# A change to a kernel

A Trainium2 kernel in raw Bass. Each change is traced through the code before it is run; then its result is given, and at the end why.

## The inputs

From the reference program:

~~~python
D_MODEL = 1024
BATCH = 1
SEQ = 256
DEPTH = 2
N_MIXERS = 2
PLE_DIM = 256
FFN_HIDDEN = ((8 * D_MODEL // 3 + 255) // 256) * 256
DA_HEADS = 8
DA_HEAD_DIM = D_MODEL // (2 * DA_HEADS)
Q_BLOCK = 128
NA_HEADS = 16
NA_HEAD_DIM = D_MODEL // NA_HEADS
GRID_W = 64
NA_KR = 8
NA_KC = 16
NORM_EPS = 1e-6
SUBLN_EPS = 1e-5
N_HEADS = 16
HEAD_DIM = D_MODEL // N_HEADS
HD = N_HEADS * HEAD_DIM
D_FF = ((8 * D_MODEL + 3 * 256 - 1) // (3 * 256)) * 256
BLOCK_Q = 128
N_A = DEPTH // 2
N_B = DEPTH - N_A
EPS = 1e-6
_drawn_inputs = setup_inputs
def setup_inputs(seed=0):
    out = dict(first_inputs(seed))
    for name, value in second_inputs(seed + 1).items():
        if name != "x":
            out[name + "_2"] = value
    return out
def setup_inputs(seed=0):
    import zlib
    import numpy as np
    out = dict(_drawn_inputs(seed))
    spreads = {}
    factors = {'norm_ple': 5.791,
     'da_lambda_k1': 8.0,
     'da_lambda_q2': 8.0,
     'na_b_qkv': 3.836,
     'attn_norm_g_2': 2.789,
     'shared_norm_g_2': 3.397,
     'shared_b_f_2': 5.372,
     'shared_k_norm_g_2': 8.0,
     'fox_q_norm_g_2': 8.0,
     'ple_norm_g_2': 8.0}
    for name, (base, spread) in spreads.items():
        noise = np.random.default_rng([zlib.crc32(name.encode()), seed]).standard_normal(out[name].shape)
        drawn = base * np.exp(spread * noise) if base else spread * noise
        out[name] = __import__('jax').numpy.asarray(drawn.astype(out[name].dtype))
    for name, factor in factors.items():
        out[name] = (out[name] * factor).astype(out[name].dtype)
    return out
~~~

## The kernel

This version passes the check below. Parts that the changes do not touch are left out, as marked.

~~~python
from contextlib import ExitStack
import math
import concourse.bass as bass
from concourse import mybir
F32 = mybir.dt.float32
F32R = mybir.dt.float32r
BF16 = mybir.dt.bfloat16
ALU = mybir.AluOpType
ACT = mybir.ActivationFunctionType
AX_X = mybir.AxisListType.X
P = 128
S = 256
T = S // P
D = 1024
KB = D // P
F = 2816
GC_COLS = 256
NG = F // GC_COLS
PD = 256
HG = 4
L_DA, L_NA, L_SB, L_FX = range(4)
LAYERS = 4
SCALE = 0.125
# ... lines 24 to 28 left out
RING = 6
# ... lines 30 to 37 left out
QK_UNITS, V_UNITS = KB // 2, KB // 4
GROUP_UNITS = QK_UNITS + V_UNITS
U_WO = U_QKV + HG * GROUP_UNITS
# ... lines 41 to 43 left out
U_FFN = U_GU0 + 4
U_DOWN_LAST = U_FFN + 6 * (NG - 1)
U_PROJ = U_DOWN_LAST + 2
U_GATE = U_PROJ + 2
UNITS = U_GATE + KB
G_WO, G_DOWN, G_GATE, GROUPS = 4, 5, 6, 7
def outs(b, L, g):
    if b < 2:
        return GROUPS * L + g
    return (GROUPS - HG // 2) * L + (g // 2 if g < G_WO else g - HG // 2)
def count(labels):
    return {x: n + 1 for n, x in enumerate(labels)}
PE_STEPS = {
    L_DA: [["evacqk"], ["turnqk"], ["scores0"], ["scores1"], [], ["turnp0"], ["pv0", "turnp1"], ["pv1*"], ["turno*"]],
    L_NA: [["evacqk"], ["turnqk"], ["scores0"], ["scores1"], [], ["turnp0"], ["turnp1"], ["pvt*"]],
    L_SB: [["evacqk"], ["turnqk"], ["scores0"], ["scores1"], [], ["turnp0"], ["turnp1"], ["pvt*"]],
    L_FX: [["evacqk"], [], ["turnqk"], ["scores0"], ["scores1"], ["turnp0"], ["turnp1"], ["pvt*"]],
}
ACT_STEPS = {
    L_DA: [["evacqk"], ["turnqk"], [], ["exp0"], ["exp1"], ["turnp0"], ["pv0", "turnp1"], ["pv1*"], ["turno*"]],
    L_NA: [["evacqk"], ["turnqk"], [], ["exp0"], ["exp1"], ["turnp0"], ["turnp1"], ["pvt*"]],
    L_SB: [["evacqk"], ["turnqk"], [], ["exp0"], ["exp1"], ["turnp0"], ["turnp1"], ["pvt*"]],
# ... lines 66 to 76 stand in the diff
V_WAITS = {L_DA: {"pv0": 8, "pv1": 9, "turno": 10}, L_NA: {"pvt": 8}, L_SB: {"pvt": 8}, L_FX: {"pvt": 8}}
def steps(tables, L, s, behind=False):
    found = []
    for j in range(HG)[::-1]:
        r = s - GROUP_UNITS * j - QK_UNITS
        if L == L_FX and j == 0 and r > 0:
            r = r if r == 1 else r - 1 if r > 2 else -1
        if 0 <= r < len(tables[L]) + 2:
# ... lines 85 to 88 left out
            for name in names:
                late = name.endswith("+") or name.endswith("*") and j < HG - 1
                if late == behind:
                    found.append((name.rstrip("+*"), j))
    return found
def keys(L, t):
    return P if L >= L_SB and t == 0 else S
def split_scores(L):
    return L < L_SB
def p_blocks(L, t):
    n = keys(L, t) // P
# ... lines 100 to 105 stand in the diff
def turn_events():
    ev = []
    for L in range(LAYERS):
        for s in range(UNITS):
            for n, first in enumerate((0, U_GU0, U_GATE - 1)):
                if s in (first, first + 1) and (L, n) != (0, 0):
# ... lines 112 to 119 stand in the diff
                    ev += [("p", L, j, t, n) for n in range(len(p_blocks(L, t)) // 4)]
                elif name in ("pv0", "pv1"):
                    ev.append(("pv", L, j, int(name[-1])))
                elif name in ("turno", "pvt"):
                    ev.append(("o", L, j))
            if U_FFN <= s < U_DOWN_LAST and (s - U_FFN) % 6 == 1:
                ev += [("g", L, (s - U_FFN) // 6, t) for t in range(T)]
            if s == U_DOWN_LAST - 1:
                ev += [("g", L, NG - 1, t) for t in range(T)]
    return ev
EV_LIST = turn_events()
EV = {x: n for n, x in enumerate(EV_LIST)}
SPLIT = count([x for x in EV_LIST if x[0] in ("x", "o", "g") or x[0] == "qk" and split_scores(x[1])])
NORMS = [(L, n) for L in range(2) for n in range(3)] + [(1, 3)] + [(L, n) for L in range(2, 4) for n in range(3)]
NORM = count(NORMS)
# ... lines 135 to 138 left out
GAIN_SHARED, GAIN_SUB, GAIN_K, GAIN_Q, GAIN_FINAL, GAIN_ROWS = 96, 104, 105, 106, 107, 115
# ... lines 140 to 162 left out
def build(nc, a, out):
    ctx = ExitStack()
    with ctx:
        def sb(name, shape, dt=F32):
            return ctx.enter_context(nc.sbuf_tensor(name, shape, dt))
        def ps(name, shape):
            return ctx.enter_context(nc.psum_tensor(name, shape, F32))
        def sem(name):
            return ctx.enter_context(nc.semaphore(name))
        raw = sb("raw", [P, RING, 1024])
        whi = sb("whi", [P, RING, 1024], F32R)
        wlo = sb("wlo", [P, RING, 1024], F32R)
        h = sb("h", [P, T, D])
        xhi = sb("xhi", [P, KB, S], F32R)
        xlo = sb("xlo", [P, KB, S], F32R)
# ... lines 178 to 181 left out
        qklo = split_qg
# ... lines 183 to 185 left out
        qkv = sb("qkv", [P, 2, T, 768])
        qkT = sb("qkT", [P, 4, S], F32R)
        z = sb("z", [P, T, 1024])
        aT = sb("aT", [P, T, 1024])
        bias = sb("bias", [P, T, HG, 1024])
        x_t = aT[:, :, :].rearrange("p t c -> p (t c)").rearrange("p (k s) -> p k s", s=S)
        o = sb("o", [P, T, 256])
        nab = sb("nab", [P, 2, 768])
        fin_gain = sb("fin_gain", [P, D])
# ... lines 195 to 203 stand in the diff
        mx = sb("mx", [P, T, 4])
        sums = sb("sums", [P, T, 4])
        rsum = sb("rsum", [P, T, 4])
        lamc = sb("lamc", [P, T, 2])
        ss_o = sb("ss_o", [P, T, 2])
        r_o = sb("r_o", [P, T, 2])
        ss_h = sb("ss_h", [P, T, 8])
        r_h = sb("r_h", [P, T, 8])
# ... lines 212 to 229 left out
        rpb_dram = nc.dram_tensor("rpb_scratch", (120, 2, RPB_ROW), F32, kind="Internal").ap()
        nfc_dram = nc.dram_tensor("nfc_scratch", (16, S), F32, kind="Internal").ap()
        acc = [ps(f"acc{b}", [P, 512]) for b in range(4)]
        sc = ps("sc", [P, 2, 512])
        tb = [ps(f"turn{b}", [P, 512]) for b in range(2)]
        weights_in = [sem(f"weights_in{i}") for i in range(RING)]
        iota_ready, dist_ready = sem("iota_ready"), sem("dist_ready")
        part_in = [sem(f"part_in{i}") for i in range(4)]
        hi_done, lo_done, unit_done = sem("hi_done"), sem("lo_done"), sem("unit_done")
        acc_done = sem("acc_done")
        bank_out = [sem(f"bank_out{b}") for b in range(4)]
# ... lines 241 to 246 stand in the diff
        turn_out = [sem(f"turn_out{b}") for b in range(2)]
        x_in, nab_in = [sem(f"x_in{t}") for t in range(T)], [sem(f"nab_in{i}") for i in range(2)]
        x_t_in, x_t_hi, x_t_lo = [sem(f"x_t_in{b}") for b in range(QK_UNITS)], sem("x_t_hi"), sem("x_t_lo")
        gains_in, side_in, misc_in = sem("gains_in"), sem("side_in"), sem("misc_in")
        side_hi, side_lo, lam_loaded = sem("side_hi"), sem("side_lo"), sem("lam_loaded")
        gains_ready = sem("gains_ready")
        consts, zero_ready = sem("consts"), sem("zero_ready")
        scaled_ready = sem("scaled_ready")
        ss_ready, rstd_ready, fin_ready = sem("ss_ready"), sem("rstd_ready"), sem("fin_ready")
        scores_done, z_ready, mx_ready, e_ready = (sem("scores_done"), sem("z_ready"), sem("mx_ready"),
                                                   sem("e_ready"))
        p_ready = sem("p_ready")
        a_ready, sp_ready, arg_ready = sem("a_ready"), sem("sp_ready"), sem("arg_ready")
        so_ready, ro_ready = sem("so_ready"), sem("ro_ready")
        rpb_load, rpb_store = sem("rpb_load"), sem("rpb_store")
        bias_ready, rpb_in = sem("bias_ready"), sem("rpb_in")
        sq_ready, sh_ready, rh_ready = sem("sq_ready"), sem("sh_ready"), sem("rh_ready")
        lam_dot, lam_exp = sem("lam_dot"), sem("lam_exp")
        wf_g, wf_hi, wf_ready = sem("wf_g"), sem("wf_hi"), sem("wf_ready")
        f_ready, f_sp, nfc_ready, nfc_store, nfc_load = (sem("f_ready"), sem("f_sp"), sem("nfc_ready"),
                                                         sem("nfc_store"), [sem(f"nfc_load{j}") for j in range(HG)])
        act_link, dve_link, pool_link = sem("act_link"), sem("dve_link"), sem("pool_link")
        out_stored = sem("out_stored")
        def acc_wait(eng, L, g, b, last):
            jobs = HG + HG // 2
            if g < HG:
                done, own = g + (g + b // 2) // 2 + 1, b % 2 == 0
            else:
                done, own = jobs + 3 * (g - HG) + b + 1, b < 3
            if own:
                eng.wait_ge(acc_done, (jobs + 3 * (GROUPS - HG)) * L + done)
            else:
                eng.wait_ge(unit_done, UNITS * L + last + 1)
        def wait_out(eng, e):
            eng.wait_ge(turn_out[e % 2], e // 2 + 1)
        def rs(L, n, t):
# ... lines 283 to 296 left out
        def _(sp):
# ... lines 298 to 317 left out
            def gu_parts(L, u, b, c0):
                gate, up, at = gate_up(L)
                dst = raw[:, u % RING, :].rearrange("p (k s c) -> p s k c", k=2, s=2)
                parts = []
                for sx, (w, off) in enumerate(((gate, 0), (up, at))):
                    src = w[2 * b * P:(2 * b + 2) * P, bass.ds(c0 + off, GC_COLS)]
                    parts.append((dst[:, sx], src.rearrange("(k p) c -> p k c", p=P), 1))
                return parts
            for L in range(LAYERS):
                base = UNITS * L
                v_w = v_cols[L]
                for s in range(U_QKV, U_WO):
# ... lines 330 to 341 left out
                    else:
                        w, at = v_w
                        kb, c = 2 * (b - QK_UNITS) + V_UNITS * 2 * (j % 2), at + j // 2 * 512
# ... lines 345 to 355 left out
                with sp.Fori(0, NG - 1) as i:
# ... lines 357 to 359 left out
                    for b in range(2):
                        u = base + U_FFN + 4 + b
                        src = down_w[L].rearrange("(g k p) c -> g k p c", k=2, p=P)[bass.ds(i, 1), b]
                        load(u, [(raw[:, u % RING, :], src.rearrange("g p c -> p (g c)"), 2)], i)
                def proj_parts(u, half):
                    dst = raw[:, u % RING, :].rearrange("p (k c) -> p k c", k=2)
# ... lines 366 to 382 left out
        def _(pool):
            links = [0]
            def link(ins):
                links[0] += 1
                ins.then_inc(pool_link, 1)
                pool.wait_ge(pool_link, links[0])
# ... lines 389 to 395 left out
            def alibi(j):
                pool.wait_ge(dist_ready, T)
                for blk in range(2):
                    slope = 2.0 ** -(2 * j + blk + 1)
                    for t in range(T):
                        for par in range(2):
                            at = par * 512 + blk * 256
                            last = pool.tensor_scalar(bias[:, t, j, at:at + S], dist[:, t, :], -slope, 1.0 / SCALE,
# ... lines 404 to 436 left out
            def load_nab(j):
                src = a["na_b_qkv"].rearrange("a (s c) -> a s c", s=3)[:, :, j * 256:j * 256 + 256]
# ... lines 439 to 461 left out
            def rpb_gather(t, r2, j):
                for par in range(2):
                    src = bass.AP(tensor=rpb_dram.tensor,
                                  offset=((4 * j + par) * 15 + 7 - 2 * t - r2) * RPB_ROW + 15 - 63,
                                  ap=[[1, 64], [2 * 15 * RPB_ROW, 2], [1, 256]])
                    dst = bias[64 * r2:64 * r2 + 64, t, j, par * 512:par * 512 + 512]
                    pool.dma_start(dst.rearrange("p (x c) -> p x c", x=2), src).then_inc(rpb_in, 16)
            def rpb_window(t, j):
                for par in range(2):
                    b = bias[:, t, j, par * 512:par * 512 + 512].rearrange("p (r c) -> p r c", c=64)
                    last = pool.tensor_tensor(b, b, window[:, ::-1].unsqueeze(1).to_broadcast([P, 8, 64]), ALU.add)
                return last
            alibi(0)
            for L in range(LAYERS):
# ... lines 476 to 506 left out
                if L == L_DA:
# ... lines 508 to 510 left out
                    for n, (t, j) in enumerate(pieces):
# ... lines 512 to 515 left out
                        last = rpb_window(t, j)
# ... lines 517 to 521 left out
        def _(act):
            links = [0]
            def link(ins):
                links[0] += 1
                ins.then_inc(act_link, 1)
                act.wait_ge(act_link, links[0])
# ... lines 528 to 533 left out
            def split(u, parts, turns=0):
                act.wait_ge(weights_in[u % RING], turns * 32 + landed(u))
                if not isinstance(turns, int) or u >= RING:
                    act.wait_ge(unit_done, turns * 6 + (u - RING + 1))
                for c0, c1, g in parts:
                    scale = 1.0 if g is None else gain[:, g:g + 1]
                    ins = act.activation(whi[:, u % RING, c0:c1], raw[:, u % RING, c0:c1], ACT.Copy, scale=scale)
                ins.then_inc(hi_done, 1)
            def split_first(u):
                for k in range(2):
                    g = GAIN_MIX[0] + 2 * u + k
                    act.wait_ge(part_in[2 * u + k], 16)
                    act.activation(whi[:, u, 512 * k:512 * k + 512], raw[:, u, 512 * k:512 * k + 512], ACT.Copy,
                                   scale=gain[:, g:g + 1]).then_inc(hi_done, 1)
# ... lines 548 to 560 left out
            def turn_x(L, n, quarters):
                for q in quarters:
                    hf, t = halves(q)
                    e = EV[("x", L, n, q)]
                    act.wait_ge(turned, e + 1)
                    act.activation(xhi[:, 4 * hf:4 * hf + 4, t * P:(t + 1) * P],
                                   tb[e % 2][:, :].rearrange("p (k c) -> p k c", k=4), ACT.Copy).then_inc(turn_hi, 1)
            def attention(L, name, j):
                t = int(name[-1]) if name[-1] in "01" else 0
                B = j % 2
# ... lines 571 to 577 stand in the diff
                            acc_wait(act, L, j, t, GROUP_UNITS * j + QK_UNITS - 1)
                            act.activation(nab[:, t, 0:512], acc[t][:, :], ACT.Square).then_inc(sq_ready, 1)
                        return
                    act.wait_ge(rstd_ready, NORM[(L, 0)])
                    for t in range(T):
# ... lines 583 to 588 stand in the diff
                    for t in range(T):
                        e = EV[("qk", L, j, t)]
                        act.wait_ge(turned, e + 1)
                        src = tb[e % 2][:, :].rearrange("p (k c) -> p k c", k=4)
                        dst = qkT[:, :, t * P:(t + 1) * P]
                        if split_scores(L):
                            act.activation(dst, src, ACT.Copy).then_inc(turn_hi, 1)
                            continue
                        dst = qk32[:, :, t * P:(t + 1) * P]
                        if L == L_FX:
                            act.activation(dst[:, 0:2], src[:, 0:2], ACT.Copy, scale=gain[:, GAIN_Q:GAIN_Q + 1])
                            ins = act.activation(dst[:, 2:4], src[:, 2:4], ACT.Copy,
                                                 scale=gain[:, GAIN_K:GAIN_K + 1])
                        else:
                            ins = act.activation(dst, src, ACT.Copy)
                        ins.then_inc(turn_out[e % 2], 1)
                elif name.startswith("exp"):
                    if L == L_SB:
# ... lines 607 to 609 left out
                        act.activation(zt, zt, ACT.Sigmoid).then_inc(sp_ready, 1)
                    else:
# ... lines 612 to 615 left out
                        for x in range(4):
                            ins = act.activation(zt[:, x, :], zt[:, x, :], ACT.Exp, bias=mx[:, t, x:x + 1],
                                                 scale=-1.0, accum_out=sums[:, t, x:x + 1])
                        ins.then_inc(e_ready, 1)
                elif name.startswith("turnp"):
                    e = EV[("p", L, j, t, 0)]
                    act.wait_ge(turned, e + 1)
                    dst = aT[:, t, 0:512]
                    if kk == P:
                        dst = aT[:, t, :].rearrange("p (x k c) -> p x k c", k=2, c=P)[:, :, 0, :]
# ... lines 626 to 658 left out
            for L in range(LAYERS):
# ... lines 660 to 754 left out
                for q in range(4):
                    hf, t = halves(q)
                    acc_wait(act, L, G_GATE, q, UNITS - 1)
                    act.activation(aT[:, t, hf * 512:hf * 512 + 512], acc[q][:, :], ACT.Sigmoid,
                                   scale=rs(L, 2, t)).then_inc(gate_sig, 1)
# ... lines 760 to 762 left out
        def _(dve):
            links = [0]
            def link(ins):
                links[0] += 1
                ins.then_inc(dve_link, 1)
                dve.wait_ge(dve_link, links[0])
            def split(u, parts, turns=0):
                dve.wait_ge(hi_done, turns * 6 + splits(u))
                for c0, c1, g in parts:
                    w, hi, lo = (x[:, u % RING, c0:c1] for x in (raw, whi, wlo))
                    if g is None:
                        ins = dve.tensor_tensor(lo, w, hi.bitcast(F32), ALU.subtract)
                    else:
                        ins = dve.scalar_tensor_tensor(out=lo, in0=w, scalar=gain[:, g:g + 1],
# ... lines 777 to 799 left out
            def add_to_h(L, g, last, quarters):
                for q in quarters:
                    hf, t = halves(q)
                    acc_wait(dve, L, g, q, last)
                    hq = h[:, t, hf * 512:hf * 512 + 512]
                    dve.tensor_tensor(hq, acc[q][:, :], hq, ALU.add).then_inc(bank_out[q], 1)
            def gated_side(L, quarters):
                for q in quarters:
# ... lines 808 to 811 left out
                    dve.tensor_tensor(aT[:, t, c], aT[:, t, c], z[:, t, c], ALU.mult).then_inc(gated, 1)
                    dve.wait_ge(gated, 4 * L + q + 1)
                    dve.tensor_tensor(h[:, t, c], h[:, t, c], aT[:, t, c], ALU.add).then_inc(bank_out[q], 1)
            def final_scaled():
                for q in range(4):
                    dve.wait_ge(bank_out[q], outs(q, 2, 0))
                for t in range(T):
                    dve.tensor_tensor(aT[:, t, :], h[:, t, :], fin_gain[:, :], ALU.mult).then_inc(scaled_ready, 1)
            def final_norm():
                dve.wait_ge(rstd_ready, NORM[(1, 3)])
                dve.wait_ge(turned, EV[("x", 2, 0, 3)] + 1)
                for t in range(T):
                    dve.scalar_tensor_tensor(out=h[:, t, :], in0=h[:, t, :], scalar=rs(1, 3, t),
                                             in1=fin_gain[:, :], op0=ALU.mult, op1=ALU.mult).then_inc(fin_ready, 1)
            def scores(L, j, t):
                kk = keys(L, t)
                zt = z[:, t, :].rearrange("p (x c) -> p x c", c=S)[:, :, 0:kk]
                src = sc[:, :, :].rearrange("p q (b c) -> p (q b) c", c=S)[:, :, 0:kk]
                if L == L_DA:
                    dve.wait_ge(bias_ready, j + 1)
                elif L in (L_NA, L_SB):
                    dve.wait_ge(bias_ready, HG + T)
                elif L == L_FX:
                    dve.wait_ge(bias_ready, HG + T + j + 1)
# ... lines 836 to 842 stand in the diff
                    add, to, prod = bias[:, t, j, x * S:x * S + kk], zt[:, x, :], src[:, x, :]
                    if L == L_NA:
                        add, to, prod = (y.rearrange("p (r c) -> p r c", c=64) for y in (add, to, prod))
                        add = add[:, :, ::-1]
                    ins = dve.tensor_tensor_reduce(out=to, in0=prod, in1=add, scale=-SCALE, scalar=3e38, op0=ALU.add,
                                                   op1=ALU.min, accum_out=mx[:, t, x:x + 1])
                ins.then_inc(z_ready, 1)
                if L == L_FX:
# ... lines 851 to 853 left out
                    dve.tensor_tensor(mx[:, t, :], mx[:, t, :], fq, ALU.subtract).then_inc(mx_ready, 1)
            def after_exp(L, j, t):
                kk = keys(L, t)
                if L == L_SB:
                    zt = z[:, t, :].rearrange("p (x c) -> p x c", c=S)[:, :, 0:kk]
# ... lines 859 to 870 left out
                if L == L_DA:
                    link(dve.tensor_scalar(lamc[:, t, :], rsum[:, t, 2:4], lam[:, 1:2], None, ALU.mult))
                    for b in range(2):
                        e0, e1 = (z[:, t, q * 512 + b * 256:q * 512 + b * 256 + 256] for q in range(2))
                        link(dve.tensor_scalar(e1, e1, lamc[:, t, b:b + 1], None, ALU.mult))
                        ins = dve.scalar_tensor_tensor(out=e0, in0=e0, scalar=rsum[:, t, b:b + 1], in1=e1,
                                                       op0=ALU.mult, op1=ALU.add)
                    ins.then_inc(a_ready, 1)
                    return
                zt = z[:, t, :].rearrange("p (x c) -> p x c", c=S)[:, :, 0:kk]
                dve.tensor_tensor(zt, zt, rsum[:, t, :].unsqueeze(2).to_broadcast([P, 4, kk]), ALU.mult)\
                    .then_inc(p_ready, 1)
# ... lines 883 to 888 stand in the diff
                    half = name == "evacv"
                    if half and j % 2 == 0:
                        return
                    if L == L_NA and not half:
                        dve.wait_ge(nab_in[B], 16 * (j // 2 + 1))
                        for t in range(T):
                            acc_wait(dve, L, j, t, GROUP_UNITS * j + QK_UNITS - 1)
                            dve.scalar_tensor_tensor(out=qkv[:, B, t, 0:512], in0=acc[t][:, :],
                                                     scalar=rs(L, 0, t), in1=nab[:, B, 0:512], op0=ALU.mult,
                                                     op1=ALU.add).then_inc(bank_out[t], 1)
                    elif half:
                        for t in range(T):
                            acc_wait(dve, L, j, 2 + t, GROUP_UNITS * (j + 1) - 1)
                            dst = qkv[:, :, t, 512:768]
                            src = acc[2 + t][:, :].rearrange("p (x c) -> p x c", x=2)
                            if L == L_NA:
                                dve.scalar_tensor_tensor(out=dst, in0=src, scalar=rs(L, 0, t),
                                                         in1=nab[:, :, 512:768], op0=ALU.mult,
                                                         op1=ALU.add).then_inc(bank_out[2 + t], 1)
                            else:
                                dve.tensor_scalar(dst, src, rs(L, 0, t), None, ALU.mult).then_inc(bank_out[2 + t], 1)
                    if L == L_FX and not half:
                        for t in range(T):
# ... lines 912 to 917 stand in the diff
                        lo_half(("qk", L, j, t), qklo[at], qkT[at],
                                tb[e % 2][:, :].rearrange("p (k c) -> p k c", k=4), e)
                elif name == "headnorm":
                    for t in range(T):
                        dve.wait_ge(rh_ready, 2 * j + t + 1)
                        dve.tensor_tensor(qkv[:, B, t, 0:512].rearrange("p (x c) -> p x c", c=64),
                                          acc[t][:, :].rearrange("p (x c) -> p x c", c=64),
                                          r_h[:, t, :].unsqueeze(2).to_broadcast([P, 8, 64]), ALU.mult)\
                            .then_inc(bank_out[t], 1)
                elif name == "mask":
                    dve.wait_ge(nfc_load[j], 16)
                    src = bias[:, 1, j, :].rearrange("p (x c) -> p x c", c=S)
                    dst = bias[:, 0, j, :].rearrange("p (x c) -> p x c", c=S)
                    m = incl[:, :].unsqueeze(1).to_broadcast([P, 4, P])
                    dve.tensor_tensor(dst[:, :, 0:P], src[:, :, 0:P], m, ALU.add)
                    dve.tensor_tensor(src[:, :, P:S], src[:, :, P:S], m, ALU.add).then_inc(bias_ready, 1)
# ... lines 934 to 939 left out
                elif name.startswith("turnp"):
                    if ("p", L, j, t, 1) in EV:
                        e = EV[("p", L, j, t, 1)]
                        dve.wait_ge(turned, e + 1)
                        dve.tensor_copy(aT[:, t, 512:1024], tb[e % 2][:, :]).then_inc(turn_out[e % 2], 1)
                elif name in ("pv0", "pv1"):
                    e = EV[("pv", L, j, t)]
                    dve.wait_ge(ro_ready, 2 * j + t + 1)
                    dve.tensor_tensor(o[:, t, :].rearrange("p (x c) -> p x c", x=2),
                                      tb[e % 2][:, 0:256].rearrange("p (x c) -> p x c", x=2),
                                      r_o[:, t, :].unsqueeze(2).to_broadcast([P, 2, P]), ALU.mult)\
                        .then_inc(turn_out[e % 2], 1)
                elif name in ("turno", "pvt"):
# ... lines 953 to 958 stand in the diff
                    dve.wait_ge(sig_done, turns * per + (wait_base + t + 1))
                    dve.scalar_tensor_tensor(out=sg, in0=banks[t][:, 256:512], scalar=rs(L, 1, t), in1=sg,
                                             op0=ALU.mult, op1=ALU.mult).then_inc(gmid, 1)
                for t in range(T):
                    sg = aT[:, 0, t * 256:t * 256 + 256]
                    dve.wait_ge(gmid, turns * per + (wait_base + t + 1))
                    dve.scalar_tensor_tensor(out=aT[:, 1, t * 256:t * 256 + 256], in0=banks[t][:, 0:256],
                                             scalar=rs(L, 1, t), in1=sg, op0=ALU.mult, op1=ALU.mult)\
# ... lines 967 to 970 left out
            def split_x(b):
                dve.wait_ge(x_t_hi, b + 1)
                dve.tensor_tensor(xlo[:, 2 * b:2 * b + 2, :], x_t[:, 2 * b:2 * b + 2, :],
                                  xhi[:, 2 * b:2 * b + 2, :].bitcast(F32), ALU.subtract).then_inc(x_t_lo, 1)
# ... lines 975 to 981 left out
            for L in range(LAYERS):
                base = UNITS * L
                for s in range(U_FFN):
                    if s == U_GU0:
                        add_to_h(L, G_WO, U_GU0 - 1, [0, 1])
                        turn_x(L, 1, [0])
                        add_to_h(L, G_WO, U_GU0 - 1, [2])
                        turn_x(L, 1, [1])
                        add_to_h(L, G_WO, U_GU0 - 1, [3])
                    if s == U_GU0 + 1:
                        turn_x(L, 1, halves_at(1))
                    if s == 1 and L:
                        turn_x(L, 0, halves_at(1))
# ... lines 995 to 1000 stand in the diff
                    if (L, s) == (2, U_GU0 - 2):
                        dve.wait_ge(fin_ready, T)
                    if L == L_FX and s == 2:
                        e = EV[("flog", L)]
                        dve.wait_ge(turned, e + 1)
                        dve.tensor_copy(fT, tb[e % 2][0:16, 0:S]).then_inc(turn_out[e % 2], 1)
                    if L == L_FX and s == 3:
                        e = EV[("flogB", L)]
                        dve.wait_ge(rstd_ready, NORM[(L, 0)])
                        dve.wait_ge(turned, e + 1)
                        bp = bf[:, :].rearrange("p (j b q) -> p q j b", q=2, b=2)
                        for t in range(T):
                            for q in range(2):
                                fd = f[:, t, :].rearrange("p (j q b) -> p q j b", q=2, b=2)[:, q]
                                fs = tb[e % 2][:, 16 * t:16 * t + 16].rearrange("p (j q b) -> p q j b", q=2, b=2)[:, q]
                                ins = dve.scalar_tensor_tensor(out=fd, in0=fs, scalar=rs(L, 0, t), in1=bp[:, q],
                                                               op0=ALU.mult, op1=ALU.add)
                        ins.then_inc(turn_out[e % 2], 1)
                    if L == L_FX and s == 5:
                        e = EV[("flogT", L)]
                        dve.wait_ge(turned, e + 1)
                        dve.tensor_copy(fT, tb[e % 2][0:16, 0:S]).then_inc(turn_out[e % 2], 1)
# ... lines 1023 to 1026 left out
                    if L == L_FX and s == 6:
                        e = EV[("fcum", L)]
                        dve.wait_ge(turned, e + 1)
                        ins = dve.tensor_scalar(nfc[:, :, :], tb[e % 2][:, 0:32].rearrange("p (t c) -> p t c", t=T),
                                                SCALE, None, ALU.mult)
                        ins.then_inc(turn_out[e % 2], 1)
# ... lines 1033 to 1060 left out
                    if L == L_SB and s == 8:
                        dst = wfg[:, :, :].rearrange("p k (j q b) -> p q k j b", q=2, b=2)
                        src = wf[:, :, :].rearrange("p k (j b q) -> p q k j b", q=2, b=2)
                        gg = gain[:, GAIN_SHARED:GAIN_SHARED + KB].unsqueeze(2).unsqueeze(3).to_broadcast([P, KB, 4, 2])
                        for q in range(2):
                            ins = dve.tensor_tensor(dst[:, q], src[:, q], gg, ALU.mult)
# ... lines 1067 to 1115 left out
        def _(pe):
            def use(e, turns=0):
                if e >= 2:
                    pe.wait_ge(turn_out[e % 2], turns + e // 2)
# ... lines 1120 to 1125 left out
            def wide_unit(L, s, kb, xh, xl, first, last, g, turns=0):
                u = UNITS * L + s
                ready(u, turns)
                for b in range(4):
                    half, t = halves(b)
# ... lines 1131 to 1138 left out
            def wide_last(L, s, kb, xh, xl, g, behind):
                ready(UNITS * L + s + 1)
                for b in range(4):
                    half, t = halves(b)
                    cols = slice(half * 512, half * 512 + 512)
                    for k in range(2):
# ... lines 1145 to 1147 left out
                        if b == 3:
                            ins.then_inc(unit_done, 1)
                        elif k == 1:
                            ins.then_inc(acc_done, 1)
                        behind(b, k)
            def x_wait(L, n, s, first, t):
                if (L, n) == (0, 0):
                    if s < QK_UNITS and t == 0:
                        pe.wait_ge(x_t_lo, s + 1)
                elif s in (first, first + 2):
                    wait_out(pe, EV[("x", L, n, (2 if s > first else 0) + t)])
            def first_pair(L, n, s, behind):
                wait_out(pe, EV[("x", L, n, 0)])
                for t in range(T):
                    if t:
                        wait_out(pe, EV[("x", L, n, t)])
                    if GROUPS * L and n == 0:
                        pe.wait_ge(bank_out[t], GROUPS * L)
                    for b in range(2):
# ... lines 1167 to 1169 left out
                        for k in range(2):
                            ins = three(acc[t][:, :], xhi[:, 2 * b + k, t * P:(t + 1) * P],
                                        xlo[:, 2 * b + k, t * P:(t + 1) * P], whi[:, u % RING, 512 * k:512 * k + 512],
                                        wlo[:, u % RING, 512 * k:512 * k + 512], b == 0 and k == 0, False)
                        if t == 1:
                            ins.then_inc(unit_done, 1)
                    if t == 0:
                        behind()
            def qkv_unit(L, s):
                u, j, b = UNITS * L + s, s // GROUP_UNITS, s % GROUP_UNITS
# ... lines 1180 to 1185 stand in the diff
                    bank = 2 * half + t
                    x_wait(L, 0, s, 0, t)
                    if first and outs(bank, L, j):
                        pe.wait_ge(bank_out[bank], outs(bank, L, j))
                    for k in range(2):
                        cols = slice(512 * k, 512 * k + 512)
                        if u < 2 and t == 0:
                            pe.wait_ge(lo_done, 2 * u + k + 1)
                        ins = three(acc[bank][:, :], xhi[:, kb + k, t * P:(t + 1) * P],
# ... lines 1195 to 1200 stand in the diff
                u = UNITS * L + s
                ready(u, turns)
                for t in range(T):
                    dst = acc[t][:, :] if s < U_FFN else sc[:, t, :]
                    x_wait(L, 1, s, U_GU0, t)
                    if b == 0 and s >= U_FFN:
                        if isinstance(turns, int) and turns == 0:
                            pe.wait_ge(z_ready, ATT[(L, HG - 1, T - 1)])
# ... lines 1209 to 1217 left out
                ins.then_inc(unit_done, 1)
            def proj_unit(L, s, half):
# ... lines 1220 to 1234 left out
                ins.then_inc(unit_done, 1)
            def turn(e, blocks, width=P):
                for n, src in enumerate(blocks):
                    rows, cols = src.shape[0], src.shape[1]
                    ins = pe.transpose(tb[e % 2][0:cols, n * rows:(n + 1) * rows], src, ident[0:rows, 0:rows])
                ins.then_inc(turned, 1)
            def turn_x(L, n, quarters, h_ready):
                for q in quarters:
                    hf, t = halves(q)
                    e = EV[("x", L, n, q)]
                    use(e)
                    h_ready(q)
                    turn(e, [h[:, t, (4 * hf + k) * P:(4 * hf + k + 1) * P] for k in range(4)])
# ... lines 1248 to 1253 stand in the diff
                        use(e)
                        pe.wait_ge(bank_out[t], GROUPS * L + j + 1)
# ... lines 1256 to 1262 stand in the diff
                    if L and j == 0 and t == 0:
                        pe.wait_ge(proj_out, 4 * L)
                    kk = keys(L, t)
                    tile = slice(t * P, (t + 1) * P)
                    rows = [slice(64 * q, 64 * q + 64) for q in range(2)]
                    for b in range(2):
                        dst = [sc[:, q, b * S:b * S + kk] for q in range(2)]
# ... lines 1270 to 1279 left out
                elif name.startswith("turnp"):
# ... lines 1281 to 1284 left out
                    else:
                        pe.wait_ge(p_ready, SOFT[(L, j, t)] - SOFT[(L_DA, HG - 1, T - 1)])
# ... lines 1287 to 1292 left out
                elif name in ("pv0", "pv1"):
# ... lines 1294 to 1296 left out
                    for kt in range(T):
                        pe.wait_ge(bank_out[2 + kt], outs(2 + kt, L, j) + 1)
# ... lines 1299 to 1332 left out
            def down_unit(L, s, b, g, first, last, turns=0):
                gh, gl = (ohi, olo) if last is not None else (ghi, glo)
                if b == 0:
                    for t in range(T):
                        e = EV[("g", L, g, t)]
                        pe.wait_ge(turn_out[e % 2], turns + (e // 2 + 1))
# ... lines 1339 to 1344 left out
            for L in range(LAYERS):
                def h_start(q, L=L):
                    pe.wait_ge(bank_out[q], outs(q, L, 0))
                def h_ffn(q):
                    pe.wait_ge(bank_out[q], outs(q, L, G_WO + 1))
# ... lines 1350 to 1355 left out
                for s in range(U_FFN):
                    if L == L_FX and s in FORGET:
                        e = EV[(FORGET[s], L)]
                        use(e)
                        if FORGET[s] == "flog":
# ... lines 1361 to 1363 left out
                            for kb in range(KB):
                                ins = three(tb[e % 2][0:16, 0:S], wfhi[:, kb, :], wflo[:, kb, :], xhi[:, kb, :],
                                            xlo[:, kb, :], kb == 0, kb == KB - 1)
                            ins.then_inc(turned, 1)
                        elif FORGET[s] == "flogB":
                            wait_out(pe, EV[("flog", L)])
                            turn(e, [fT[:, t * P:(t + 1) * P] for t in range(T)])
                        elif FORGET[s] == "flogT":
                            pe.wait_ge(f_ready, 1)
                            turn(e, [f2[:, t, :] for t in range(T)])
# ... lines 1374 to 1379 stand in the diff
                        first_pair(L, 0, s, lambda: turn_x(L, 0, halves_at(1), h_start))
                    elif s == U_GU0:
                        first_pair(L, 1, s, lambda: turn_x(L, 1, halves_at(1), h_ffn))
                    elif s == 1 and L or s in (U_GU0 + 1, U_WO + KB - 1):
                        pass
                    elif s < U_WO:
                        qkv_unit(L, s)
                    elif s < U_WO + KB - 2:
                        kb = s - U_WO
                        wait_out(pe, EV[("o", L, kb // 2)])
                        wide_unit(L, s, kb, ohi, olo, kb == 0, False, G_WO)
                    elif s < U_GU0:
                        wait_out(pe, EV[("o", L, HG - 1)])
# ... lines 1393 to 1425 left out
def layouts(inputs):
# ... lines 1427 to 1436 left out
    qk = [inputs[n][0] for n in ('da_w_qkv', 'na_w_qkv', 'sb_w_qkv_2')]
    qk = [(w[:, 0:D], w[:, D:2 * D]) for w in qk] + [(inputs['fox_w_q_2'][0], inputs['shared_w_kvf_2'][:, 0:D])]
# ... lines 1439 to 1458 left out
~~~

## The check

Each version is built for the chip and then run in the instruction-level simulator with its race detector on. The run must end, and the outputs must be finite and agree with the reference within bounds. A version can fail by a data race, a semaphore race, a deadlock, NaN or inf, wrong values, a read of memory that it has not written, or a refusal by the build. The simulator fills memory that was never written with NaN and refuses most reads of bytes that still belong to an earlier tile.

## Change 1, to the kernel above

~~~diff
--- before.py
+++ after.py
@@ -66,11 +66,11 @@
     L_FX: [["evacqk"], [], ["turnqk"], [], ["exp0", "exp1+"], ["turnp0"], ["turnp1"], ["pvt*"]],
 }
 DVE_STEPS = {
-    L_DA: [[], ["turnqk"], ["evacv", "scores0"], ["scores1"], ["post0"], ["post1"], ["pv0", "turnp1"], ["pv1*"],
+    L_DA: [["evacqk"], ["turnqk"], ["evacv", "scores0"], ["scores1"], ["post0"], ["post1"], ["pv0", "turnp1"], ["pv1*"],
            ["turno*"]],
     L_NA: [["evacqk"], ["turnqk"], ["evacv", "scores0"], ["scores1"], ["post0"], ["turnp0", "post1"], ["turnp1"],
            ["pvt*"]],
-    L_SB: [[], [], ["evacv", "scores0"], ["scores1"], ["post0", "post1"], ["turnp0"], ["turnp1"], ["pvt*"]],
+    L_SB: [["evacqk"], [], ["evacv", "scores0"], ["scores1"], ["post0", "post1"], ["turnp0"], ["turnp1"], ["pvt*"]],
     L_FX: [["evacqk"], ["headnorm"], ["evacv"], ["mask", "scores0"], ["scores1", "post0"], ["turnp0", "post1"], ["turnp1"],
            ["pvt*"]],
 }
@@ -100,6 +100,10 @@
     if L == L_DA:
         return [(0, b, k) for b in range(2) for k in range(n)]
     return [(q, b, k) for q in range(2) for b in range(2) for k in range(n)]
+def across(L, j):
+    return L == L_DA or L == L_SB and j > 0
+RS_SLOT = {L_DA: 5, L_SB: 6}
+ACROSS = count([(L, j, b) for L in range(LAYERS) for j in range(HG) for b in range(2) if L == L_DA and across(L, j)])
 FORGET = {2: "flog", 3: "flogB", 5: "flogT", 6: "fcum"}
 def halves_at(r):
     return (2 * r, 2 * r + 1)
@@ -112,8 +116,10 @@
                     ev += [("x", L, n, q) for q in halves_at(s - first)]
             if L == L_FX and s in FORGET:
                 ev.append((FORGET[s], L))
+            if RS_SLOT.get(L) == s:
+                ev.append(("rs", L))
             for name, j in steps(PE_STEPS, L, s) + steps(PE_STEPS, L, s, True):
-                if name == "turnqk":
+                if name == "turnqk" and not across(L, j):
                     ev += [("qk", L, j, t) for t in range(T)]
                 elif name.startswith("turnp"):
                     t = int(name[-1])
@@ -195,9 +201,11 @@
         qk32 = fin_gain[:, :].rearrange("p (k c) -> p k c", k=4)
         ident = sb("ident", [P, P])
         gain = sb("gain", [P, GAIN_ROWS])
-        junk = sb("junk", [P, D], BF16)
+        spare = sb("spare", [P, D // 2])
+        junk, rs_across = spare[:, :].bitcast(BF16), spare[:, 0:S]
         ss = sb("ss", [P, len(NORMS), T])
         v2 = sb("v2", [P, T])
+        rs_scale = sb("rs_scale", [P, T])
         rstd = sb("rstd", [P, len(NORMS), T])
         powm = sb("powm", [P, 8])
         eps_h = sb("eps_h", [P, T])
@@ -241,6 +249,7 @@
         gu_done, gu_out = sem("gu_done"), sem("gu_out")
         sig_done, gmid = sem("sig_done"), sem("gmid")
         gated = sem("gated")
+        qk_hi, qk_lo = sem("qk_hi"), sem("qk_lo")
         proj_out, gate_sig = sem("proj_out"), sem("gate_sig")
         turned = sem("turned")
         turn_hi = sem("turn_hi")
@@ -571,7 +580,12 @@
                 kk = keys(L, t)
                 zt = z[:, t, :].rearrange("p (x c) -> p x c", c=S)[:, :, 0:kk]
                 if name == "evacqk":
-                    if L == L_NA:
+                    if L in (L_DA, L_NA):
+                        return
+                    if across(L, j):
+                        acc_wait(act, L, j, 0, GROUP_UNITS * j + QK_UNITS - 1)
+                        act.activation(qk32[:, 0:2, :], acc[0][:, :].rearrange("p (c s) -> p c s", c=2), ACT.Copy)\
+                            .then_inc(bank_out[0], 1)
                         return
                     if L == L_FX:
                         for t in range(T):
@@ -583,6 +597,14 @@
                         acc_wait(act, L, j, t, GROUP_UNITS * j + QK_UNITS - 1)
                         act.activation(qkv[:, B, t, 0:512], acc[t][:, :], ACT.Copy, scale=rs(L, 0, t))\
                             .then_inc(bank_out[t], 1)
+                elif name == "turnqk" and across(L, j):
+                    if L == L_SB:
+                        return
+                    for b in range(2):
+                        act.wait_ge(bank_out[b], GROUPS * L + j + 1)
+                        act.activation(qkT[:, 2 * b:2 * b + 2, :],
+                                       qkv[:, B, b, 0:512].rearrange("p (c s) -> p c s", c=2), ACT.Copy)\
+                            .then_inc(qk_hi, 1)
                 elif name == "turnqk":
                     if L == 2 and j == 0:
                         act.wait_ge(fin_ready, T)
@@ -836,7 +858,8 @@
                 dve.wait_ge(scores_done, ATT[(L, j, t)])
                 if L == L_SB:
                     m = strict[:, S - kk:S] if t == 0 else strict[:, :]
-                    dve.scalar_tensor_tensor(out=zt, in0=src, scalar=SCALE, in1=m.unsqueeze(1).to_broadcast([P, 4, kk]),
+                    scale = rs_scale[:, t:t + 1] if across(L, j) else SCALE
+                    dve.scalar_tensor_tensor(out=zt, in0=src, scalar=scale, in1=m.unsqueeze(1).to_broadcast([P, 4, kk]),
                                              op0=ALU.mult, op1=ALU.add).then_inc(z_ready, 1)
                     return
                 for x in range(4):
@@ -883,6 +906,10 @@
             def attention(L, name, j):
                 t = int(name[-1]) if name[-1] in "01" else 0
                 B = j % 2
+                if name == "evacqk" and L in (L_DA, L_SB):
+                    if across(L, j) and (L, j) != (L_DA, 0):
+                        qk_scaling(L, j)
+                    return
                 if name in ("evacqk", "evacv"):
                     if L != L_FX or name == "evacv":
                         dve.wait_ge(rstd_ready, NORM[(L, 0)])
@@ -912,6 +939,14 @@
                             dve.wait_ge(sq_ready, 2 * j + t + 1)
                             dve.tensor_reduce(ss_h[:, t, :], nab[:, t, 0:512].rearrange("p (x c) -> p x c", c=64),
                                               AX_X, ALU.add).then_inc(sh_ready, 1)
+                elif name == "turnqk" and across(L, j):
+                    if (L, j) == (L_DA, 0):
+                        qk_scaling(L, j)
+                    for b in range(2):
+                        dve.wait_ge(qk_hi, ACROSS[(L, j, b)])
+                        dve.tensor_tensor(qklo[:, 2 * b:2 * b + 2, :],
+                                          qkv[:, B, b, 0:512].rearrange("p (c s) -> p c s", c=2),
+                                          qkT[:, 2 * b:2 * b + 2, :].bitcast(F32), ALU.subtract).then_inc(qk_lo, 1)
                 elif name == "turnqk":
                     for t in range(T):
                         e, at = EV[("qk", L, j, t)], (slice(None), slice(None), slice(t * P, (t + 1) * P))
@@ -953,6 +988,13 @@
                     e = EV[("o", L, j)]
                     at = (slice(None), slice(2 * j, 2 * j + 2))
                     lo_half(("o", L, j), olo[at], ohi[at], tb[e % 2][:, :].rearrange("p (k c) -> p k c", k=2), e)
+            def qk_scaling(L, j):
+                for b in range(2) if L == L_DA else [1]:
+                    acc_wait(dve, L, j, b, GROUP_UNITS * j + QK_UNITS - 1)
+                    src = acc[b][:, :].rearrange("p (c s) -> p c s", c=2)
+                    by = rs_across.unsqueeze(1).to_broadcast([P, 2, S])
+                    dst = qk32[:, 2:4, :] if L == L_SB else qkv[:, j % 2, b, 0:512].rearrange("p (c s) -> p c s", c=2)
+                    dve.tensor_tensor(dst, src, by, ALU.mult).then_inc(bank_out[b], 1)
             def hidden(L, banks, wait_base, turns=0, per=0):
                 for t in range(T):
                     sg = aT[:, 0, t * 256:t * 256 + 256]
@@ -995,6 +1037,12 @@
                     if (L, s) == (2, 1):
                         dve.wait_ge(misc_in, 16 * 3)
                         final_scaled()
+                    if RS_SLOT.get(L) == s:
+                        e = EV[("rs", L)]
+                        dve.wait_ge(turned, e + 1)
+                        link(dve.tensor_scalar(rs_scale[:, :], rstd[:, NORM[(L, 0)] - 1, :], SCALE, None, ALU.mult))
+                        dve.tensor_copy(rs_across, tb[e % 2][:, 0:S]).then_inc(turn_out[e % 2], 1)
+                        wait_out(dve, e)
                     if (L, s) == (2, 3):
                         dve.wait_ge(rstd_ready, NORM[(2, 0)])
                         final_norm()
@@ -1180,6 +1228,9 @@
                 if u > 1:
                     ready(u)
                 half = b >= QK_UNITS
+                if not half and across(L, j):
+                    across_unit(L, s, j, b)
+                    return
                 kb = 2 * b if not half else 2 * (b - QK_UNITS) + V_UNITS * 2 * (j % 2)
                 first, last = kb == 0, kb == KB - 2
                 for t in range(T):
@@ -1195,6 +1246,25 @@
                                     xlo[:, kb + k, t * P:(t + 1) * P], whi[:, u % RING, cols],
                                     wlo[:, u % RING, cols], first and k == 0, last and k == 1)
                     if last and t == 0:
+                        ins.then_inc(acc_done, 1)
+                ins.then_inc(unit_done, 1)
+            def across_unit(L, s, j, b):
+                u, first, last = UNITS * L + s, b == 0, b == QK_UNITS - 1
+                for bank in range(2):
+                    x_wait(L, 0, s, 0, bank)
+                    if first and outs(bank, L, j):
+                        pe.wait_ge(bank_out[bank], outs(bank, L, j))
+                    for k in range(2):
+                        kb = 2 * b + k
+                        if u < 2 and bank == 0:
+                            pe.wait_ge(lo_done, 2 * u + k + 1)
+                        for c in range(2):
+                            w0, dst = 512 * k + 256 * bank + P * c, acc[bank][:, c * S:(c + 1) * S]
+                            wh, wl = whi[:, u % RING, w0:w0 + P], wlo[:, u % RING, w0:w0 + P]
+                            pe.matmul(dst, wh, xhi[:, kb, :], start=first and k == 0 and c == 0, stop=False)
+                            pe.matmul(dst, wl, xhi[:, kb, :], start=False, stop=False)
+                            ins = pe.matmul(dst, wh, xlo[:, kb, :], start=False, stop=last and k == 1 and c == 1)
+                    if last and bank == 0:
                         ins.then_inc(acc_done, 1)
                 ins.then_inc(unit_done, 1)
             def gu_unit(L, s, b, turns=0):
@@ -1248,6 +1318,8 @@
             def attention(L, name, j):
                 t = int(name[-1]) if name[-1] in "01" else 0
                 B = j % 2
+                if name == "turnqk" and across(L, j):
+                    return
                 if name == "turnqk":
                     for t in range(T):
                         e = EV[("qk", L, j, t)]
@@ -1256,7 +1328,12 @@
                         turn(e, [qkv[:, B, t, k * P:(k + 1) * P] for k in range(4)])
                 elif name.startswith("scores"):
                     for tt in range(T):
-                        wait_out(pe, EV[("qk", L, j, tt)])
+                        if across(L, j) and L == L_DA:
+                            pe.wait_ge(qk_lo, ACROSS[(L, j, tt)])
+                        elif across(L, j):
+                            pe.wait_ge(bank_out[tt], GROUPS * L + j + 1)
+                        else:
+                            wait_out(pe, EV[("qk", L, j, tt)])
                     n = ATT[(L, j, t)] - 1
                     if n:
                         pe.wait_ge(z_ready, n)
@@ -1374,6 +1451,10 @@
                         else:
                             pe.wait_ge(nfc_ready, 1)
                             turn(e, [nfcT[:, t * P:(t + 1) * P] for t in range(T)])
+                    if RS_SLOT.get(L) == s:
+                        use(EV[("rs", L)])
+                        pe.wait_ge(rstd_ready, NORM[(L, 0)])
+                        turn(EV[("rs", L)], [rstd[:, NORM[(L, 0)] - 1, t:t + 1].to_broadcast([P, P]) for t in range(T)])
                     for name, j in steps(PE_STEPS, L, s):
                         attention(L, name, j)
                     if s == 0 and L:
~~~

### Trace

1. Hunks in order.
 - DVE_STEPS: "evacqk" at r=0 for L_DA and L_SB.
 - `across`, `RS_SLOT`, `ACROSS`: DA all j, SB j>0; ACROSS counts 1..8 for DA.
 - `turn_events`: adds ("rs", L), drops "qk" events for across groups.
 - Buffers: `junk` becomes a BF16 view of `spare` [P,512]; `rs_across` is spare[:, 0:256]; new `rs_scale` [P,2].
 - Semaphores `qk_hi`, `qk_lo`.
 - ACT: DA evacuation removed; SB across copies acc[0] to qk32[:,0:2]; DA rounds qkv into qkT.
 - DVE: SB scale operand, `qk_scaling`, DA low half, the rs slot.
 - PE: `across_unit`, skipped turns, new score waits, the rs turn.

2. Space: `spare` is 512×4 = 2048 bytes, as `junk` was (1024×2). `rs_scale` adds 8 bytes. Growth is negligible.

3. `across_unit` arithmetic. Weight columns start at `512 * k + 256 * bank + P * c`. The old token-major bank held 512 columns for each k, and its four 128-column blocks went to qkT blocks 0..3, with 0,1 as q and 2,3 as k (FX scales 0:2 with GAIN_Q and 2:4 with GAIN_K). Bank 0 is therefore q, bank 1 is k, and c is the block. `wh` [128,128] stationary and `xhi[:, kb, :]` [128,256] moving give [128,256], channels by tokens. The targets are columns 0:256 and 256:512 of a 2 KiB bank. Shapes agree.

4. Does one `start` per bank break the second column half? The start is on `first and k == 0 and c == 0`. The Trainium skill's PSUM page states that first_mm clears the bits of the whole bank over the written quadrants, and that a later matmul without it overwrites where the bit is clear. The first c=1 matmul meets clear bits and overwrites; its later ones add. The columns are disjoint and only one start occurs, so c=0's partial is not lost.

5. Does bank 0 read tokens of t=1 before they exist? Both banks read all 256 tokens, yet `x_wait(L, 0, s, 0, bank)` names one half. Across at s<4 occurs only for DA in layer 0, where t=0 waits `x_t_lo >= s+1`; `split_x(b)` covers blocks 2b, 2b+1 over every token. SB across starts at s=6, past the waits at s=0 and 2 made for both t. Units 0 and 1 wait `lo_done` 2u+k+1 before the 512-column half they read. Closed. `first_pair` handles SB j=0, which is not across.

6. Counts on the accumulators. acc_done still rises once per group when `last and bank == 0`; `acc_wait` b=0 expects g+g//2+1: 1, 2, 4, 5 for j=0..3, with the odd V units supplying the others. b=1 waits unit_done 66-unit style through `last + 1` = 6j+4. In DA, `qk_scaling` increments bank_out[0] and bank_out[1] once per j, so j=1 waits 1, and ACT and later users see j+1. In SB, ACT raises bank 0 and DVE bank 1, once each; target 14+j+1. The changeover from ACT to DVE on bank_out[1] is ordered by PE's wait before j=1. (The layer stride is UNITS, not a fixed 66; only the offset 6j+4 matters here.)

7. Event numbering. DA loses 8 qk events, SB loses 6, and each gains one; parities may flip, but the printed users take `tb[e % 2]`, `turn_out[e % 2]`. SPLIT filters EV_LIST, so turn_hi counts follow. The rs event in layer 0 is e=0, since x events of (0,0) are excluded; `use(0)` waits nothing. DVE's `wait_out(dve, e)` asks 1 on turn_out[0] and its own copy supplies it. PE and the list both place rs before the steps of the slot.

8. Is there a cycle at s=5? PE turns rs after rstd_ready(0,0); DVE copies, then its turnqk calls `qk_scaling(0,0)`; ACT waits bank_out ≥1, raises qk_hi; DVE subtracts, raises qk_lo; PE scores at s=6 wait qk_lo 1 and 2. PE unit 6 wants bank_out ≥1, which DVE gives at s=5. For j=1 the scaling at s=10 waits units up to 9, and PE at s=9 needs only DVE's post0 of s=8. No cycle shows. The rstd producer is left out, but the old ACT step needed it at s=4.

9. Values. Each rs block is a [128,1] column broadcast to [128,128]; its transpose puts rstd[token] along the free dimension on all partitions. DA scales q and k. SB scales only k in DVE, leaves q raw in ACT, and supplies the query factor by `rs_scale[:, t:t+1]`, rstd×SCALE, per query partition. The products match the old ones. SB j=0 keeps SCALE. `link` and `wait_out` give completion waits for DVE reading its own rs_scale and rs_across.

10. Overwrite of qk32 in SB. ACT writes at j=1 after acc_done of unit 9; PE's scores1 of j=0 is issued at s=7, before it, and the skill's TensorE page states that matmuls complete in program order. DVE's half waits unit_done of the same unit. fin_gain's last read in `final_norm` precedes: ACT's j=0 waits `fin_ready`. Closed.

11. Overwrite of qkT, qklo, qkv in DA. ACT's write for j waits bank_out j+1, which follows unit 6j+3, after scores1 of j-1 at s=6j+1. qklo follows qk_hi. qkv[:, B] at j is rewritten after DVE waited qk_hi of j-2, thus after ACT's read; V columns 512:768 are not touched. PE no longer reads the q/k part there.

12. The shared `spare`. Norm (L,0) squares end before rstd_ready, hence before DVE's copy. Norm (L,1) needs h from `add_to_h`, after every `qk_scaling` on DVE. rs_across lives from s=5 to s=22 in DA, and ACT's pv0 of j=0 at s=12 forms ss_o squares or similar in left-out lines. If that discard went to low columns of junk, it would spoil j=2. Those lines are not printed; the FX squares that are printed go to `nab`, not junk. The lambda dot products are likewise unprinted. This stays open without evidence of a fault.

13. Legality: ACT and DVE read one PSUM operand each; `by` is SBUF and step 0; outputs are fp32 or F32R in SBUF; the transposed operand is SBUF fp32 with a step-0 column. The Trainium skill does not forbid a repeated source there.

14. Weighing: every printed count, order and shape holds. The riskiest new access is `rs_across` inside `spare`; its printed ends close through the rstd wait before the copy and `add_to_h` after the scaling, while hidden junk writers are the residual risk, which would show as a data race. The forecast is a pass.

Verdict before the run: it passes the check (chance of passing: 66 in 100).

### Result

The version passed the check. It also gave the right result on a Trainium2 chip.

## Why change 1 passed

A near version failed with a data race:

~~~text
RaceCondition: Single-core race (core 0)
READ(rstd) without proper synchronization with prior op WRITE(rstd) which is Pool instruction #20, but this READ is only synchronized with Pool instructions through #10.
Prior Instruction I-781 :  PL TensorTensor wait:S[pool_link]>=3 out=[dt.float32@rstd_set:[[26, 128], [1, 2]]] in=[dt.float32@rstd_set:[[26, 128], [1, 2]], dt.float32@powm_set:[[8, 128], [1, 2]]] op=AluOpType.pow  update:S[rstd_ready]++1
[cut]
~~~

From that version to this one:

~~~diff
--- before.py
+++ after.py
@@ -1040,6 +1040,6 @@
                     if RS_SLOT.get(L) == s:
                         e = EV[("rs", L)]
+                        dve.wait_ge(turned, e + 1)
                         link(dve.tensor_scalar(rs_scale[:, :], rstd[:, NORM[(L, 0)] - 1, :], SCALE, None, ALU.mult))
-                        dve.wait_ge(turned, e + 1)
                         dve.tensor_copy(rs_across, tb[e % 2][:, 0:S]).then_inc(turn_out[e % 2], 1)
                         wait_out(dve, e)
~~~

The weakest point is the new DVE read of `rstd` in the `rs` slot: `link(dve.tensor_scalar(rs_scale[:, :], rstd[:, NORM[(L, 0)] - 1, :], ...))`. Pool writes `rstd`, and no DVE wait on `rstd_ready` stands in that slot. The order comes through PE: `pe.wait_ge(rstd_ready, NORM[(L, 0)])` precedes the transposes, their completion raises `turned`, and `dve.wait_ge(turned, e + 1)` stands before the `tensor_scalar`.

The near version had that wait one line later, ahead of the copy only. Its message names the Pool `pow` write of `rstd` that updates `rstd_ready`, and a read synchronized with Pool only through #10 where #20 was needed. The reader's id is cut; it is likely this `tensor_scalar`, the one `rstd` read the moved line uncovers.

The layer is likely `L_DA`. There the slot is s=5, `evacqk` returns before its `rstd_ready` wait, and the `evacv` wait comes at s=6. In `L_SB` the printed `dve.wait_ge(rstd_ready, NORM[(2, 0)])` at s=3 already covers the slot at s=6.

The deciding rule, from the code and the message: a read of what another engine wrote needs a chain of waits from the writer's completion, placed before that read.

The trace in hindsight. Step 8 decided most: it followed the chain from `rstd_ready` through PE's turn to DVE's copy. Steps 12 and 14 placed the risk in `rs_across` and closed the copy with the rstd wait. None of them closed DVE's direct read of `rstd` by `tensor_scalar`; step 9 covered only DVE's reads of its own `rs_scale` and `rs_across`. So the place the near run exposed was approached but not tested.

Step 12's doubt about hidden `junk` writers rested on left-out lines; the race detector reported none in this run. Step 8 left the `rstd` producer to unseen lines; the message shows it as a Pool `pow`. Step 13's repeated-column transpose source was built, and gave right results on the chip.

To carry over. When a change adds a second reader of a buffer on an engine that is ordered with its writer only through another engine's semaphore, check that the wait stands before every such read, not only before the read of the other engine's output.
